# A change to a kernel

A Trainium2 kernel in raw Bass. Each change is traced through the code before it is run; then its result is given, and at the end why.

## The inputs

From the reference program:

~~~python
D_MODEL = 1024
BATCH = 1
SEQ = 512
DEPTH = 2
HEAD_DIM = 64
N_ATTN_HEADS = 8
N_IDX_HEADS = 4
IDX_DIM = 64
TOPK_MAX = 256
POOL_WINDOWS = (2, 4, 8, 16)
N_POOL_GROUPS = 4
POOL_GROUP_DIM = 64
N_MEM_HEADS = 4
N_MEM = 256
D_FF = 2816
Q_BLOCK = 128
EPS = 1e-6
ATTN_W = N_ATTN_HEADS * HEAD_DIM
POOL_W = N_POOL_GROUPS * POOL_GROUP_DIM
MEM_W = N_MEM_HEADS * HEAD_DIM
D_MIX = ATTN_W + POOL_W + MEM_W
IN_SIZES = (ATTN_W, ATTN_W, ATTN_W, N_IDX_HEADS * IDX_DIM, IDX_DIM, N_IDX_HEADS, POOL_W, MEM_W)
IN_OFFSETS = tuple(sum(IN_SIZES[:i + 1]) for i in range(len(IN_SIZES) - 1))
D_IN = sum(IN_SIZES)
kernel_name = "hybrid_dsa_pool_memory_macaron"
_drawn_inputs = setup_inputs
def setup_inputs(seed: int = 0) -> dict:
    key = jax.random.key(seed)
    ks = jax.random.split(key, 24)
    f32 = jnp.float32
    def nrm(k, shape, fan_in):
        return jax.random.normal(k, shape, f32) * (fan_in ** -0.5)
    def gain(k, shape):
        return 1.0 + 0.02 * jax.random.normal(k, shape, f32)
    return {
        "x": jax.random.normal(ks[0], (BATCH, SEQ, D_MODEL), f32),
        "mem": jax.random.normal(ks[1], (BATCH, N_MEM, D_MODEL), f32),
        "ffn1_norm": gain(ks[2], (DEPTH, D_MODEL)),
        "ffn1_gate": nrm(ks[3], (DEPTH, D_MODEL, D_FF), D_MODEL),
        "ffn1_up": nrm(ks[4], (DEPTH, D_MODEL, D_FF), D_MODEL),
        "ffn1_down": nrm(ks[5], (DEPTH, D_FF, D_MODEL), D_FF),
        "mix_norm": gain(ks[6], (DEPTH, D_MODEL)),
        "mem_norm": gain(ks[7], (DEPTH, D_MODEL)),
        "w_in": nrm(ks[8], (DEPTH, D_MODEL, D_IN), D_MODEL),
        "q_norm": gain(ks[9], (DEPTH, HEAD_DIM)),
        "k_norm": gain(ks[10], (DEPTH, HEAD_DIM)),
        "w_pool": nrm(ks[11], (DEPTH, N_POOL_GROUPS, POOL_GROUP_DIM, POOL_GROUP_DIM), POOL_GROUP_DIM),
        "pool_scale": gain(ks[12], (DEPTH, POOL_W)),
        "w_mem_kv": nrm(ks[13], (DEPTH, D_MODEL, 2 * MEM_W), D_MODEL),
        "mq_norm": gain(ks[14], (DEPTH, HEAD_DIM)),
        "mk_norm": gain(ks[15], (DEPTH, HEAD_DIM)),
        "w_out": nrm(ks[16], (DEPTH, D_MIX, D_MODEL), D_MIX),
        "ffn2_norm": gain(ks[17], (DEPTH, D_MODEL)),
        "ffn2_gate": nrm(ks[18], (DEPTH, D_MODEL, D_FF), D_MODEL),
        "ffn2_up": nrm(ks[19], (DEPTH, D_MODEL, D_FF), D_MODEL),
        "ffn2_down": nrm(ks[20], (DEPTH, D_FF, D_MODEL), D_FF),
    }
def setup_inputs(seed=0):
    import zlib
    import numpy as np
    out = dict(_drawn_inputs(seed))
    spreads = {}
    factors = {'ffn1_norm': 3.304,
     'mix_norm': 2.688,
     'mem_norm': 8.0,
     'q_norm': 8.0,
     'k_norm': 8.0,
     'pool_scale': 4.439,
     'mq_norm': 8.0,
     'mk_norm': 8.0,
     'ffn2_norm': 4.679}
    for name, (base, spread) in spreads.items():
        noise = np.random.default_rng([zlib.crc32(name.encode()), seed]).standard_normal(out[name].shape)
        drawn = base * np.exp(spread * noise) if base else spread * noise
        out[name] = __import__('jax').numpy.asarray(drawn.astype(out[name].dtype))
    for name, factor in factors.items():
        out[name] = (out[name] * factor).astype(out[name].dtype)
    return out
~~~

## The kernel

This version passes the check below. Parts that the changes do not touch are left out, as marked.

~~~python
import concourse.bass as bass
from concourse import mybir
P = 128
D = 1024
T = 512
LAYERS = 2
HD = 64
HEADS = 8
IDX_HEADS = 4
MEM_HEADS = 4
MEM = 256
FF = 2816
TOPK = min(256, T // 4)
WINDOWS = (2, 4, 8, 16)
EPS = 1e-6
DC = D // P
TT = T // P
MT = MEM // P
FC = FF // P
SLOT = DC * P
RING = 4
MIX_SLOTS = (("iq", 2), ("ik", 1), ("iw", 1), ("av", 4), ("aq", 4), ("ak", 4), ("mq", 2), ("pu", 2),
             ("mk", 2), ("mv", 2), ("out", 8))
FFN_SLOTS = 2 * FC + FC
MIX_BASE = {}
_at = FFN_SLOTS
for _name, _n in MIX_SLOTS:
    MIX_BASE[_name] = _at
    _at += _n
FFN_BASE = (0, _at)
SLOTS = _at + FFN_SLOTS
assert SLOTS % RING == 0
G_FFN1, G_MIX, G_FFN2, G_MEM = 0, DC, 2 * DC, 3 * DC
G_Q, G_K, G_MQ, G_MK, G_POOL = (4 * DC + i for i in range(5))
PARAMS = 4 * DC + 4 + 2
ZT = HEADS // 2 * 2 + MEM_HEADS // 2
NORMED = ZT + MEM_HEADS // 2
Z_ROWS = 2 * ZT
MK_ROW = 32
MK_ROWS = 2 * (NORMED - ZT)
NROW = MK_ROW + MK_ROWS
C_ID = 0
C_ONES = C_ID + P
C_BLOCK = C_ONES + P
C_CAUSAL = C_BLOCK + P
C_SEL = C_CAUSAL + T
C_SEL_MK = C_SEL + ZT * Z_ROWS
C_INV = C_SEL_MK + (NORMED - ZT) * MK_ROWS
C_INVW = C_INV + 2 * 16
C_EPS = C_INVW + 2
CONSTS = C_EPS + 1
X_PARTS = 4
NEG = -1e30
TAKEN = -3e38
ROUNDS = TOPK // 8
FIRST_ROUNDS = ROUNDS - ZT
UNITS_PER_TILE = HEADS + MEM_HEADS
UNITS = TT * UNITS_PER_TILE
POOL_UNITS = (28, 31)
LAG = 3
OUT_ROUND_UNITS = (9, 11, 21, 23)
OUT_ORDER = [4, 5, 0, 1, 2, 3, 6, 7]
FILL = {UNITS - 1: 0, UNITS: 1, UNITS + 1: 4, UNITS + LAG - 1: 2, UNITS + LAG: 3}
ORDER = [0, 1, 2, 3, 4, 5, 6, 7, 8, 9, "mk"]
NORM_ORDER = [0, 4, 1, 5, 2, 6, 3, 7, 8, 9, 10, 11]
NORM_EARLY = 8
POOL_CHAIN = 14
ROUND_CHAIN = 2 * (TT - 1)
DVE_CHAIN = 104
def build(nc, x_t, mem_t, weights, pool_w, params, consts, spreads, out):
    f32, f32r = mybir.dt.float32, mybir.dt.float32r
    ALU, ACT = mybir.AluOpType, mybir.ActivationFunctionType
    ds = bass.ds
    base = -(-nc.sbuf_base // 64) * 64
    tile_b = T * 4
    def place(name, cols, at, dt=f32, parts=P):
        return nc.alloc_sbuf_tensor_at(name, [parts, cols], dt, offset=at)
    cursor = [base]
    def new(name, cols, dt=f32, parts=P):
        at = cursor[0]
        cursor[0] += -(-cols * 4 // 64) * 64
        return place(name, cols, at, dt, parts)
    x = new("x", DC * T)
    h_at = cursor[0]
    h_hi = new("h_hi", DC * T, f32r)
    h_lo = new("h_lo", DC * T, f32r)
    raw = new("raw", RING * SLOT)
    w_hi = new("w_hi", RING * SLOT, f32r)
    w_lo = new("w_lo", RING * SLOT, f32r)
    a_hi_at = cursor[0]
    a_hi = new("a_hi", FC * T, f32r)
    a_lo_at = cursor[0]
    a_lo = new("a_lo", FC * T, f32r)
    r = new("r", T)
    t1 = new("t1", 2 * T)
    t2 = new("t2", 2 * T)
    const = new("const", CONSTS)
    par = new("par", LAYERS * PARAMS)
    wpool = new("wpool", 2 * P)
    cols = new("cols", TT + TT * IDX_HEADS)
    rmem_col = new("rmem_col", MT)
    spread = new("spread", NORMED * P, f32r, NROW)
    assert cursor[0] <= nc.sbuf_usable_end, cursor[0]
    y_hi, y_lo = a_hi, a_lo
    m_hi = a_hi[:, 8 * T:8 * T + DC * MEM]
    m_lo = a_lo[:, 8 * T:8 * T + DC * MEM]
    z = place("z", ZT * T, a_hi_at + 12 * tile_b)
    mem = place("mem", DC * MEM, a_hi_at)
    u = place("u", 2 * T, a_hi_at + 4 * tile_b)
    wa = place("wa", T, a_hi_at + 11 * tile_b)
    wb = place("wb", T, a_lo_at + 11 * tile_b)
    idx = place("idx", 3 * T, a_lo_at)
    iw = place("iw", T, a_lo_at + 3 * tile_b)
    idx_hi = place("idx_hi", 3 * T, a_hi_at + 12 * tile_b, f32r)
    idx_lo = place("idx_lo", 3 * T, a_hi_at + 15 * tile_b, f32r)
    hrms = place("hrms", T, a_lo_at, parts=NROW)
    hr_hi, hr_lo = (a_lo[0:NROW, i * T:(i + 1) * T] for i in (6, 7))
    spread_in = place("spread_in", NORMED * P, a_hi_at + 4 * tile_b, parts=NROW)
    v = place("v", TT * T, a_lo_at + 12 * tile_b)
    mk = place("mk", 2 * MEM, a_lo_at + 16 * tile_b)
    mv = place("mv", MT * MEM, a_lo_at + 17 * tile_b)
# ... lines 122 to 125 left out
    negmax, rowsum, rinv = (
        place(name, UNITS, small + (MEM + i * UNITS) * 4)
        for i, name in enumerate(("negmax", "rowsum", "rinv")))
    top8 = place("top8", 8 * TT, small + (MEM + 3 * UNITS) * 4)
    sq = place("sq", DC * T, a_lo_at + 14 * tile_b)
    zn_hi = [h_hi[:, j * T:(j + 1) * T] for j in range(8)] + \
# ... lines 132 to 141 left out
    bank = [nc.alloc_psum_tensor(f"bank{i}", [P, 512], f32) for i in range(8)]
    logit_bank = [bank[0], bank[1], bank[4]]
    def chunk(t, j, n=T, size=None):
        return t[:, j * n:j * n + (size or n)]
    def con(at, n=1, parts=P):
        return const[0:parts, at:at + n]
    def sem(name):
        return nc.alloc_semaphore(name)
# ... lines 150 to 208 left out
    ypool_hi = sem("ypool_hi")
    ypool_lo = sem("ypool_lo")
    logit_done = sem("logit_done")
    lm_ready = sem("lm_ready")
# ... lines 213 to 218 left out
    pv_done = sem("pv_done")
    y_ready = sem("y_ready")
    yt_hi = sem("yt_hi")
    yt_lo = sem("yt_lo")
    dve_chain = sem("dve_chain")
    pool_chain = sem("pool_chain")
    ACC = 7
    ACC_BASE = (0, FC * ACC, FC * ACC + 8 * ACC)
    ACC_LAYER = ACC * (2 * FC + 8)
    def unit(n):
        s, h = divmod(n, UNITS_PER_TILE)
        i = TT - 1 - s
        is_mem = h >= HEADS
        return i, (h - HEADS if is_mem else h), is_mem, (MT if is_mem else i + 1)
    def group_end(g):
        s, is_mem = divmod(g, 2)
        return s * UNITS_PER_TILE + (UNITS_PER_TILE if is_mem else HEADS)
    group_after = {group_end(g): g for g in range(2 * TT)}
    def y_bank(g):
        return bank[6 if g % 2 else 5]
    def spread_bank(k):
        return bank[k % 3 if k < NORM_EARLY else (7, 6)[k % 2]]
    def query_tile(g):
        return TT - 1 - g // 2
    passed = sem("passed")
    def wait_apart(eng, s, value):
        eng.wait_ge(s, value)
        eng.sem_inc(passed, 1)
    def on_vector(n):
        return n % 2 == 1
    def group_start(g):
        return group_end(g) - (MEM_HEADS if g % 2 else HEADS)
    def copy_pt(eng, copy, l, n):
        blocks = unit(n)[3]
        eng.wait_ge(ptp_done, l * UNITS + (n + 1))
        if n >= 2:
            eng.wait_ge(pv_done, l * UNITS + (n - 1))
        copy(pt[n % 2][:, 0:blocks * P], bank[2 + n % 2][:, 0:blocks * P])\
            .then_inc(pt_ready[n % 2], 1)
    def head_rms(j):
        return (slice(0, Z_ROWS), T) if j < ZT else (slice(MK_ROW, NROW), MEM)
    with nc.Block() as block:
        @block.sync
        def _(sp):
            def load(n, pos, first=False):
                if not first:
                    sp.wait_ge(w_ready, n + (1 - RING))
                src = weights[ds(n, 1), :, :].rearrange("a p n -> (a p) n")
                sp.dma_start(raw[:, pos * SLOT:(pos + 1) * SLOT], src).then_inc(w_loaded[pos], 16)
# ... lines 268 to 287 left out
        def _(pool):
            G = nc.gpsimd
            steps = [0]
            def rest(l, n):
                pos = n[1] % RING
                s = slice(pos * SLOT, (pos + 1) * SLOT)
                pool.wait_ge(w_hi_done, l * SLOTS + n[0] + (n[1] + 1))
                G.tensor_tensor(out=w_lo[:, s], in0=raw[:, s], in1=w_hi[:, s].bitcast(f32),
                                op=ALU.subtract).then_inc(w_ready, 1)
            def step(l, ins):
                steps[0] += 1
                ins.then_inc(pool_chain, 1)
                pool.wait_ge(pool_chain, l * POOL_CHAIN + steps[0])
# ... lines 301 to 304 left out
                    def shifted_sum(p0, dst, src, by):
                        G.tensor_tensor(out=dst[p0:P, by:T], in0=src[p0:P, by:T],
                                        in1=src[p0:P, 0:T - by], op=ALU.add)
                        step(l, G.tensor_copy(dst[p0:P, 0:by], src[p0:P, 0:by]))
# ... lines 309 to 345 left out
        def _(pe):
            def mm(out_, lhsT, rhs, start=True, stop=True):
                return nc.tensor.matmul(out_, lhsT, rhs, start=start, stop=stop, skip_group_check=True)
            def passes(out_, w, act, start, stop):
                (whi, wlo), (ahi, alo) = w, act
                mm(out_, whi, ahi, start, False)
                mm(out_, whi, alo, False, False)
                return mm(out_, wlo, ahi, False, stop)
            def weight(pos, at, n=P):
                s = slice(pos * SLOT + at, pos * SLOT + at + n)
                return w_hi[:, s], w_lo[:, s]
            def pair(hi, lo, at, n=T):
                return hi[:, at:at + n], lo[:, at:at + n]
            def project_first(l, ph, n):
                for i in range(2):
                    pe.wait_ge(w_ready, l * SLOTS + (n + i + 1))
                    for part in range(2):
                        for k in range(DC):
                            if i == 0 and part == 0:
                                pe.wait_ge(hi_ready, (l * 3 + ph) * DC + (k + 1))
                            mm(bank[i][:, :], weight((n + i) % RING, k * P)[part], chunk(h_hi, k),
                               part == 0 and k == 0, False)
                for i in range(2):
                    for k in range(DC):
                        if i == 0:
                            pe.wait_ge(lo_ready, (l * 3 + ph) * DC + (k + 1))
                        last = mm(bank[i][:, :], weight((n + i) % RING, k * P)[0], chunk(h_lo, k),
                                  False, k == DC - 1)
                    last.then_inc(slot_done, 1)
            def project(l, n, to, hi, lo, width=T):
                pe.wait_ge(w_ready, l * SLOTS + (n + 1))
                for k in range(DC):
                    last = passes(to, weight(n % RING, k * P), pair(hi, lo, k * width, width),
                                  k == 0, k == DC - 1)
                last.then_inc(slot_done, 1)
            def token_sums(l, ph):
                pe.wait_ge(consts_loaded, 16)
                pe.wait_ge(ssq_ready, l * 3 + (ph + 1))
                mm(bank[4][:, :], con(C_ONES, P), chunk(sq, 0)).then_inc(sum_done, 1)
            def accumulate(pos, hi, lo, start, stop, banks=range(DC), at=0):
                for i, j in enumerate(banks):
                    last = passes(bank[j][:, :], weight(pos, j * P), (hi, lo), start, stop)
                    if at + i < ACC:
                        last.then_inc(acc_done, 1)
                    else:
                        last.then_inc(slot_done, 1)
            def ffn(l, e):
                ph, ffn_at = 2 * e, FFN_BASE[e]
                def gate_up(f, half):
                    n = ffn_at + 2 * half
                    pe.wait_ge(gu_free, (l * 2 + e) * FC + (f + (half + 1)))
                    at = l * SLOTS + ffn_at + f * 2 + 2 * half
                    for up in range(2):
                        pos = (n + up) % RING
                        pe.wait_ge(w_ready, at + (up + 1))
                        for k in range(DC):
                            last = passes(bank[2 * half + up][:, :], weight(pos, k * P),
                                          pair(h_hi, h_lo, k * T), k == 0, k == DC - 1)
                        last.then_inc(slot_done, 1)
# ... lines 405 to 412 left out
                def down(f, off, start=False, stop=False, **part):
                    at = l * SLOTS + down_at + f + off
                    pe.wait_ge(w_ready, at + 1)
                    pe.wait_ge(a_lo_ready, (l * 2 + e) * FC + (f + (off + 1)))
                    fo = f * T + off * T
                    pos = (down_at + off + (f if isinstance(f, int) else 0)) % RING
                    accumulate(pos, a_hi[:, ds(fo, T)], a_lo[:, ds(fo, T)], start, stop, **part)
# ... lines 420 to 429 left out
            def mix(l):
                def at(name, i=0):
                    return MIX_BASE[name] + i
                def heads_sum(j):
                    pe.wait_ge(zsq_ready, l * (ZT + 1) + (j + 1))
                    if ORDER[j] == "mk":
                        for i in range(2):
                            last = mm(bank[6][MK_ROW:NROW, 0:MEM],
                                      con(C_SEL_MK + i * MK_ROWS, MK_ROWS),
                                      t1[:, (j % 2) * T + i * MEM:(j % 2) * T + (i + 1) * MEM],
                                      i == 0, i == 1)
                    else:
                        last = mm(bank[6][0:Z_ROWS, :], con(C_SEL + ORDER[j] * Z_ROWS, Z_ROWS),
                                  chunk(t1, j % 2), j == 0, j == ZT - 1)
                    last.then_inc(zsum_done, 1)
# ... lines 445 to 449 left out
                def project_v(s):
                    n = at("av", s)
                    pe.wait_ge(w_ready, l * SLOTS + (n + 1))
                    for half in range(2):
                        k = 2 * s + half
                        whi, wlo = weight(n % RING, half * T, T)
                        for i in range(TT):
                            hhi, hlo = pair(h_hi, h_lo, k * T + i * P, P)
                            last = passes(bank[4 + i][:, :], (hhi, hlo), (whi, wlo),
                                          k == 0, k == DC - 1)
                    last.then_inc(slot_done, 1)
# ... lines 461 to 463 left out
                for i in range(TT):
                    mm(bank[3][:, i:i + 1], r[0:1, i * P:(i + 1) * P], con(C_ONES, 1, 1))
                for i in range(TT):
                    last = mm(bank[3][:, TT + 4 * i:TT + 4 * i + 4], iw[0:4, i * P:(i + 1) * P],
                              con(C_ID, 4, 4))
                last.then_inc(cols_done, 1)
# ... lines 470 to 484 left out
                pe.wait_ge(mssq_ready, l + 1)
                mm(bank[2][:, 0:MEM], con(C_ONES, P), sq[:, 0:MEM]).then_inc(msum_done, 1)
                def project_z(t, name, i):
                    if t < 6:
                        pe.wait_ge(relu_ready, (l + 1) * 12)
                    elif t == 6:
                        pe.wait_ge(mrms_ready, l + 1)
                    elif t == 7:
                        pe.wait_ge(cols_ready, l + 1)
                    else:
                        pe.wait_ge(proj_ready, l * 17 + (t - 3))
                    project(l, at(name, i), bank[t % 4][:, :], h_hi, h_lo)
# ... lines 497 to 505 left out
                for i in range(MT):
                    last = mm(bank[7][:, i:i + 1], rmem[0:1, i * P:(i + 1) * P], con(C_ONES, 1, 1))
                last.then_inc(mcols_done, 1)
                project_z(12, "mq", 0)
                heads_sum(6)
                project_z(13, "mq", 1)
                heads_sum(7)
                project_z(14, "pu", 0)
                heads_sum(8)
                heads_sum(9)
                project_z(15, "pu", 1)
                def spread_rms(k):
                    j = NORM_ORDER[k]
                    if k == 0:
                        pe.wait_ge(spread_ready, l + 1)
                        pe.wait_ge(hr_lo_ready, l * 2 + 1)
                    if k < 3:
                        pe.wait_ge(proj_ready, l * 17 + (13 + k))
                    elif k < NORM_EARLY:
                        pe.wait_ge(zn_ready, l * NORMED + (k - 2))
                    elif k == NORM_EARLY:
                        pe.wait_ge(mcols_ready, l + 1)
                    elif k == NORM_EARLY + 1:
                        pe.wait_ge(hrms_ready, (l + 1) * 2)
                    else:
                        pe.wait_ge(zn_ready, l * NORMED + (k - 1))
                    if j == ZT:
                        pe.wait_ge(hr_lo_ready, l * 2 + 2)
                    rows, n = head_rms(j)
                    to = spread_bank(k)[:, 0:n]
                    mm(to, spread[rows, j * P:(j + 1) * P], hr_hi[rows, 0:n], True, False)
                    mm(to, spread[rows, j * P:(j + 1) * P], hr_lo[rows, 0:n], False, True)\
                        .then_inc(spread_done, 1)
                spread_rms(0)
                spread_rms(1)
                pe.wait_ge(m_lo_ready, l + 1)
                project(l, at("mk", 0), bank[4][:, 0:MEM], m_hi, m_lo, MEM)
                spread_rms(2)
                spread_rms(3)
                spread_rms(4)
                project(l, at("mk", 1), bank[4][:, MEM:2 * MEM], m_hi, m_lo, MEM)
                spread_rms(5)
                spread_rms(6)
                pe.wait_ge(w_ready, l * SLOTS + (at("mv") + 2))
                for i in range(MT):
                    for k in range(DC):
                        s, q = divmod(k, 4)
                        last = passes(bank[5][:, i * MEM:(i + 1) * MEM],
                                      pair(m_hi, m_lo, k * MEM + i * P, P),
                                      weight(at("mv", s) % RING, q * MEM, MEM), k == 0, k == DC - 1)
                        if i == MT - 1 and q == 3:
                            last.then_inc(slot_done, 1)
                    if i == 0:
                        spread_rms(7)
                        heads_sum(10)
                pools_after = max(g for n, g in group_after.items() if n + 2 < POOL_UNITS[0])
                def pool_map(i):
                    pe.wait_ge(pool_w_loaded, (l + 1) * 16)
                    pe.wait_ge(pooled_ready, l * 2 + (i + 1))
                    if i == 0:
                        pe.wait_ge(rt_ready, l * 2 * TT + (pools_after + 1))
                    else:
                        pe.wait_ge(ypool_lo, l * 2 + 1)
                    mm(bank[7][:, :], chunk(wpool, i, P),
                       chunk(u, i)).then_inc(pool_done, 1)
                pe.wait_ge(zn_ready, l * NORMED + NORM_EARLY)
                pe.wait_ge(proj_ready, (l + 1) * 17)
                def out_chunk(k, banks=range(DC), done=0):
                    n, c = at("out", k), OUT_ORDER[k]
                    if done < ACC:
                        pe.wait_ge(w_ready, l * SLOTS + (n + 1))
                    accumulate(n % RING, chunk(y_hi, c), chunk(y_lo, c), k == 0, k == DC - 1,
                               banks, done)
                def fill(b):
                    if b == 0:
                        pe.wait_ge(ypool_lo, (l + 1) * 2)
                    if b in (0, 1, 4):
                        pe.wait_ge(lm_ready, l * UNITS + (UNITS - 2 + (0, 1, 4).index(b)))
                    else:
                        pe.wait_ge(pt_ready[b % 2], (l + 1) * (UNITS // 2))
                    at_fill = list(FILL.values()).index(b)
                    out_chunk(0, [b], at_fill)
                    out_chunk(1, [b], at_fill)
                def logits(n):
                    i, h, is_mem, blocks = unit(n)
                    if n >= 3:
                        pe.wait_ge(lm_ready, l * UNITS + (n - 2))
                    p0, j = HD * (h % 2), h // 2
                    qt, kt = (8 + j, 10 + j) if is_mem else (j, 4 + j)
                    if i == TT - 1:
                        pe.wait_ge(zlo_ready, l * NORMED + (NORM_ORDER.index(kt) + 1))
                    q = [t[qt][p0:p0 + HD, i * P:(i + 1) * P] for t in (zn_hi, zn_lo)]
                    k = [t[kt][p0:p0 + HD, 0:blocks * P] for t in (zn_hi, zn_lo)]
                    passes(logit_bank[n % 3][:, 0:blocks * P], q, k, True, True)\
                        .then_inc(logit_done, 1)
                def transpose_p(n):
                    i, h, is_mem, blocks = unit(n)
                    pe.wait_ge(p_ready, l * UNITS + (n + 1))
                    if n >= 2:
                        pe.wait_ge(pt_ready[n % 2], l * (UNITS // 2) + n // 2)
                    for b in range(blocks):
                        last = nc.tensor.transpose(bank[2 + n % 2][:, b * P:(b + 1) * P],
                                                   prob[n % 4][:, b * P:(b + 1) * P], con(C_ID, P))
                    last.then_inc(ptp_done, 1)
                def times_v(n):
                    i, h, is_mem, blocks = unit(n)
                    pe.wait_ge(pt_ready[n % 2], l * (UNITS // 2) + (n // 2 + 1))
                    g = 2 * (TT - 1 - i) + is_mem
                    if h == 0 and g >= 2:
                        pe.wait_ge(y_ready, l * 2 * TT + (g - 1))
                    if n == 0:
                        pe.wait_ge(mv_ready, (l + 1) * MT)
                    if g == 1 and h == 0:
                        pe.wait_ge(zn_ready, (l + 1) * NORMED)
                    p0, j = HD * (h % 2), h // 2
                    for b in range(blocks):
                        val = mv[:, b * MEM + h * HD:b * MEM + (h + 1) * HD] if is_mem else \
                            v[:, b * T + h * HD:b * T + (h + 1) * HD]
                        last = mm(y_bank(g)[p0:p0 + HD, j * P:(j + 1) * P], val,
                                  pt[n % 2][:, b * P:(b + 1) * P], b == 0, b == blocks - 1)
                    last.then_inc(pv_done, 1)
                def spread_sums(g):
                    pe.wait_ge(rinv_ready, l * 2 * TT + (g + 1))
                    if g >= 1:
                        pe.wait_ge(rt_ready, l * 2 * TT + g)
                    if g > pools_after:
                        pe.wait_ge(ypool_lo, (l + 1) * 2)
                    for at_n in range(group_start(g), group_end(g)):
                        j, h = divmod(at_n - group_start(g), 2)
                        last = mm(bank[7][h * HD:(h + 1) * HD, j * P:(j + 1) * P],
                                  rinv[:, at_n:at_n + 1].broadcast_to([P, HD]), con(C_ID, P))
                    last.then_inc(rt_done, 1)
                for n in range(UNITS + LAG + 1):
                    if n in POOL_UNITS:
                        pool_map(POOL_UNITS.index(n))
                    if n < UNITS:
                        logits(n)
                    if NORM_EARLY + n < NORMED:
                        spread_rms(NORM_EARLY + n)
                    if n - 2 in group_after:
                        spread_sums(group_after[n - 2])
                    if 0 <= n - LAG < UNITS:
                        transpose_p(n - LAG)
                    if n in FILL:
                        fill(FILL[n])
                    if 0 <= n - LAG - 1 < UNITS:
                        times_v(n - LAG - 1)
                pe.wait_ge(yt_lo, l * 2 * TT + (2 * TT - 1))
                out_chunk(0, [5], len(FILL))
                out_chunk(1, [5], len(FILL))
                free = list(FILL.values()) + [5]
                out_chunk(2, free)
                pe.wait_ge(yt_lo, (l + 1) * 2 * TT)
                for k in range(3):
                    out_chunk(k, [6, 7], len(free))
                for k in range(3, DC):
                    out_chunk(k)
            pe.sem_inc(slot_done, RING)
            with pe.Fori(0, LAYERS) as l:
                ffn(l, 0)
                mix(l)
                ffn(l, 1)
        @block.scalar
        def _(act):
            def prepare(l, ph, gain, last_slot):
                for j in range(DC):
                    act.wait_ge(x_new, (l * 3 + ph) * DC + (j + 1))
                    nc.scalar.activation(chunk(h_hi, j), chunk(x, j), ACT.Copy,
                                         scale=par[:, ds(l * PARAMS + (gain + j), 1)])\
                        .then_inc(hi_ready, 1)
                if ph == 0:
                    for n in range(2 - RING, -1):
                        round_ahead(l, n)
                round_ahead(l, last_slot)
                for half in range(2):
                    s = slice(half * 4 * T, (half + 1) * 4 * T)
                    nc.scalar.activation(sq[:, s], x[:, s], ACT.Square).then_inc(sq_ready, 1)
            def root(l, ph):
                act.wait_ge(consts_loaded, 16)
                act.wait_ge(sum_done, l * 3 + (ph + 1))
                nc.scalar.activation(r[:, :], bank[4][:, :], ACT.Sqrt, bias=con(C_EPS),
                                     scale=1.0 / D).then_inc(rms_ready, 1)
            def round_ahead(l, n, off=0):
                pos = (n + RING) % RING
                s = slice(pos * SLOT, (pos + 1) * SLOT)
                act.wait_ge(slot_done, l * SLOTS + off + (n + RING + 1))
                act.wait_ge(w_loaded[pos], 16 * (SLOTS // RING) * l + off * (16 // RING)
                            + 16 * ((n + RING) // RING + 1))
                nc.scalar.activation(w_hi[:, s], raw[:, s], ACT.Copy).then_inc(w_hi_done, 1)
            def ffn(l, e):
                at = FFN_BASE[e]
                prepare(l, 2 * e, (G_FFN1, G_FFN2)[e], at - 1)
                root(l, 2 * e)
                with act.Fori(0, FC // 2) as i:
                    f = i * 2
                    for half in range(2):
# ... lines 702 to 708 left out
                        nc.scalar.activation(a_hi[:, ds(f * T + half * T, T)], chunk(t2, half),
                                             ACT.Copy).then_inc(a_hi_ready, 1)
                down = at + 2 * FC
                with act.Fori(0, (FC - 1) // RING) as i:
# ... lines 713 to 717 left out
            def mix(l):
                prepare(l, 1, G_MIX, MIX_BASE["iq"] - 1)
                round_ahead(l, MIX_BASE["iq"])
                act.dma_start(mem[:, :], mem_t[:, :]).then_inc(mem_loaded, 16)
                act.dma_start(wpool[:, :], pool_w[ds(l, 1), :, :].rearrange("a p n -> (a p) n"))\
                    .then_inc(pool_w_loaded, 16)
                act.dma_start(spread_in[:, :], spreads[:, :]).then_inc(spread_loaded, 16)
# ... lines 725 to 727 left out
                for j in range(DC):
                    s = slice(j * MEM, (j + 1) * MEM)
                    nc.scalar.activation(m_hi[:, s], mem[:, s], ACT.Copy,
                                         scale=par[:, ds(l * PARAMS + (G_MEM + j), 1)])\
                        .then_inc(m_hi_ready, 1)
                round_ahead(l, MIX_BASE["ik"])
                nc.scalar.activation(sq[:, 0:DC * MEM], mem[:, :], ACT.Square).then_inc(msq_ready, 1)
                for j in range(3):
                    act.wait_ge(proj_ready, l * 17 + (j + 1))
                    nc.scalar.activation(chunk(idx_hi, j), chunk(idx, j), ACT.Copy)\
                        .then_inc(idx_hi_ready, 1)
                round_ahead(l, MIX_BASE["iw"])
# ... lines 740 to 747 left out
                        nc.scalar.activation(chunk(t2, n % 2, T, (i + 1) * P), bank[n % 2][:, 0:(i + 1) * P],
                                             ACT.Relu, scale=HD ** -0.5 * IDX_HEADS ** -0.5)\
                            .then_inc(relu_ready, 1)
                        n += 1
                act.wait_ge(spread_loaded, (l + 1) * 16)
                nc.scalar.activation(spread[:, :], spread_in[:, :], ACT.Copy).then_inc(spread_ready, 1)
                round_ahead(l, MIX_BASE["av"] + 2)
                round_ahead(l, MIX_BASE["av"] + 3)
                act.wait_ge(msum_done, l + 1)
                nc.scalar.activation(rmem[:, :], bank[2][:, 0:MEM], ACT.Sqrt, bias=con(C_EPS),
                                     scale=1.0 / D).then_inc(mrms_ready, 1)
                act.wait_ge(cols_ready, l + 1)
                for i in range(TT):
                    nc.scalar.activation(chunk(v, i), bank[4 + i][:, :], ACT.Copy,
                                         scale=cols[:, i:i + 1]).then_inc(v_ready, 1)
                def squares(j):
                    act.wait_ge(proj_ready, l * 17 + (5 + j if j < ZT else 17))
                    if j >= 2:
                        act.wait_ge(zsum_done, l * (ZT + 1) + (j - 1))
                    src = mk[:, :] if ORDER[j] == "mk" else chunk(z, ORDER[j])
                    nc.scalar.activation(chunk(t1, j % 2), src, ACT.Square).then_inc(zsq_ready, 1)
                def split_hi(k):
                    j = NORM_ORDER[k]
                    act.wait_ge(zn_ready, l * NORMED + (k + 1))
                    t = chunk(z, j) if j < ZT else chunk(mk, j - ZT, MEM)
                    nc.scalar.activation(zn_hi[j], t, ACT.Copy).then_inc(zhi_ready, 1)
                def head_root(stage):
                    rows, n = head_rms(stage * ZT)
                    act.wait_ge(zsum_done, l * (ZT + 1) + (ZT + stage))
                    nc.scalar.activation(hrms[rows, 0:n], bank[6][rows, 0:n], ACT.Sqrt,
                                         bias=const[rows, C_EPS:C_EPS + 1],
                                         scale=1.0 / HD).then_inc(hrms_ready, 1)
                def head_hi(stage):
                    rows, n = head_rms(stage * ZT)
                    act.wait_ge(hinv_ready, l * 2 + (stage + 1))
                    nc.scalar.activation(hr_hi[rows, 0:n], hrms[rows, 0:n], ACT.Copy)\
                        .then_inc(hr_hi_ready, 1)
                for j in range(ZT):
                    round_ahead(l, MIX_BASE["aq"] + j)
                    squares(j)
                round_ahead(l, MIX_BASE["pu"])
                head_root(0)
                head_hi(0)
                round_ahead(l, MIX_BASE["pu"] + 1)
                for k in range(5):
                    split_hi(k)
                squares(ZT)
                for k in range(5, NORM_EARLY):
                    split_hi(k)
                head_root(1)
                act.wait_ge(slot_done, l * SLOTS + (RING + MIX_BASE["mv"] + 2))
                act.wait_ge(mcols_ready, l + 1)
                for i in range(MT):
                    nc.scalar.activation(chunk(mv, i, MEM), chunk(bank[5], i, MEM), ACT.Copy,
                                         scale=rmem_col[:, i:i + 1]).then_inc(mv_ready, 1)
                head_hi(1)
                def pool_hi(i):
                    act.wait_ge(pool_done, l * 2 + (i + 1))
                    nc.scalar.activation(chunk(y_hi, 4 + i), bank[7][:, :], ACT.Copy,
                                         scale=par[:, ds(l * PARAMS + (G_POOL + i), 1)])\
                        .then_inc(ypool_hi, 1)
                def act_copy(to, src):
                    return nc.scalar.activation(to, src, ACT.Copy)
                def exps(n):
                    i, h, is_mem, blocks = unit(n)
                    act.wait_ge(lm_ready, l * UNITS + (n + 1))
                    if n >= 4:
                        act.wait_ge(ptp_done, l * UNITS + (n - 3))
                    nc.scalar.activation(prob[n % 4][:, 0:blocks * P], chunk(t2, n % 2, T, blocks * P),
                                         ACT.Exp, bias=negmax[:, n:n + 1], scale=-1.0,
                                         accum_out=rowsum[:, n:n + 1]).then_inc(p_ready, 1)
                def copy_rt(g):
                    act.wait_ge(rt_done, l * 2 * TT + (g + 1))
                    if g >= 1:
                        act.wait_ge(y_ready, l * 2 * TT + g)
                    c = (group_end(g) - group_start(g)) // 2 * P
                    nc.scalar.activation(rt[:, 0:c], bank[7][:, 0:c], ACT.Copy).then_inc(rt_ready, 1)
                def split_y(g):
                    i, is_mem = query_tile(g), g % 2
                    n = 2 if is_mem else 4
                    y = y_hi[:, (6 if is_mem else 0) * T:(8 if is_mem else 4) * T]
                    act.wait_ge(y_ready, l * 2 * TT + (g + 1))
                    nc.scalar.activation(y.rearrange("p (c t) -> p c t", t=T)[:, :, i * P:(i + 1) * P],
                                         yt[:, 0:n * P].rearrange("p (c t) -> p c t", t=P),
                                         ACT.Copy).then_inc(yt_hi, 1)
                for n in range(UNITS + LAG + 2):
                    if 0 <= n - LAG < UNITS and not on_vector(n - LAG):
                        copy_pt(act, act_copy, l, n - LAG)
                    if n < UNITS:
                        exps(n)
                    if NORM_EARLY + n < NORMED:
                        split_hi(NORM_EARLY + n)
                    if n in OUT_ROUND_UNITS:
                        round_ahead(l, MIX_BASE["out"] - RING + OUT_ROUND_UNITS.index(n))
                    if n - 1 in POOL_UNITS:
                        pool_hi(POOL_UNITS.index(n - 1))
                    if n - 2 in group_after:
                        copy_rt(group_after[n - 2])
                    if n - LAG - 1 in group_after:
                        split_y(group_after[n - LAG - 1])
                for k in range(DC - 1):
                    round_ahead(l, MIX_BASE["out"] + k)
            act.wait_ge(params_loaded, 16)
            round_ahead(0, -RING)
            round_ahead(0, 1 - RING)
            with act.Fori(0, LAYERS) as l:
                ffn(l, 0)
                mix(l)
                ffn(l, 1)
        @block.vector
        def _(dve):
            V = nc.vector
            links = [0]
            def link(l, ins):
                links[0] += 1
                ins.then_inc(dve_chain, 1)
                dve.wait_ge(dve_chain, l * DVE_CHAIN + links[0])
# ... lines 865 to 877 left out
            def invert(l, ph):
                dve.wait_ge(rms_ready, l * 3 + (ph + 1))
                V.reciprocal(r[:, :], r[:, :]).then_inc(r_ready, 1)
                wait_apart(dve, r_ready, l * 3 + (ph + 1))
            def update(l, ph, acc_at, slot_at, scale):
                for j in range(DC):
                    if j < ACC:
                        dve.wait_ge(acc_done, l * ACC_LAYER + (acc_at + j + 1))
                    else:
                        dve.wait_ge(slot_done, l * SLOTS + (RING + slot_at))
                    V.scalar_tensor_tensor(out=chunk(x, j), in0=bank[j][:, :], scalar=scale,
                                           in1=chunk(x, j), op0=ALU.mult, op1=ALU.add)\
                        .then_inc(x_new, 1)
# ... lines 891 to 914 left out
            def mix(l):
                prepare(l, 1, G_MIX)
                invert(l, 1)
                def evacuate(j, slot, out_, in_, rr):
                    dve.wait_ge(slot_done, l * SLOTS + (RING + slot + 1))
                    V.tensor_tensor(out=out_, in0=in_, in1=rr, op=ALU.mult).then_inc(proj_ready, 1)
# ... lines 921 to 957 left out
                def take_largest(before):
                    tiles = [(score[:, score_at[i]:score_at[i] + (i + 1) * P],
                              top8[:, 8 * i:8 * (i + 1)]) for i in range(TT - 1, 0, -1)]
                    for k, (s, top) in enumerate(tiles):
                        wait_apart(dve, dve_chain, before + (k - len(tiles) + 1))
                        V.max(top, s).then_inc(dve_chain, 1)
                    for k, (s, top) in enumerate(tiles):
                        wait_apart(dve, dve_chain, before + (k + 1))
                        V.match_replace(s, top, s, TAKEN).then_inc(dve_chain, 1)
                with dve.Fori(0, FIRST_ROUNDS) as q:
                    take_largest(l * DVE_CHAIN + q * ROUND_CHAIN + links[0])
                links[0] += ROUND_CHAIN * FIRST_ROUNDS
                dve.wait_ge(mrms_ready, l + 1)
                V.reciprocal(rmem[:, :], rmem[:, :]).then_inc(rmem_ready, 1)
                for j in range(ZT):
                    tile = ORDER[j]
                    name, i = ("aq", "ak", "mq")[tile // 4], tile % 4
                    evacuate(4 + j, MIX_BASE[name] + i, chunk(z, tile), bank[tile % 4][:, :],
                             r[:, :])
                    take_largest(l * DVE_CHAIN + links[0])
                    links[0] += ROUND_CHAIN
                dve.wait_ge(mcols_done, l + 1)
                V.tensor_copy(rmem_col[:, :], bank[7][:, 0:MT]).then_inc(mcols_ready, 1)
                evacuate(14, MIX_BASE["pu"], chunk(u, 0), bank[2][:, :], r[:, :])
                def head_inverse(stage):
                    rows, n = head_rms(stage * ZT)
                    dve.wait_ge(hrms_ready, l * 2 + (stage + 1))
                    V.reciprocal(hrms[rows, 0:n], hrms[rows, 0:n]).then_inc(hinv_ready, 1)
                def head_lo(stage):
                    rows, n = head_rms(stage * ZT)
                    dve.wait_ge(hr_hi_ready, l * 2 + (stage + 1))
                    V.tensor_tensor(out=hr_lo[rows, 0:n], in0=hrms[rows, 0:n],
                                    in1=hr_hi[rows, 0:n].bitcast(f32),
                                    op=ALU.subtract).then_inc(hr_lo_ready, 1)
                def normalise(k):
                    j = NORM_ORDER[k]
                    gain = ([G_Q] * 4 + [G_K] * 4 + [G_MQ] * 2 + [G_MK] * 2)[j]
                    dve.wait_ge(spread_done, l * NORMED + (k + 1))
                    t = chunk(z, j) if j < ZT else chunk(mk, j - ZT, MEM)
                    V.scalar_tensor_tensor(out=t, in0=t, scalar=par[:, ds(l * PARAMS + gain, 1)],
                                           in1=spread_bank(k)[:, 0:head_rms(j)[1]], op0=ALU.mult,
                                           op1=ALU.mult).then_inc(zn_ready, 1)
                head_inverse(0)
                dve.wait_ge(dve_chain, l * DVE_CHAIN + links[0])
                V.tensor_scalar(score[:, :], score[:, :], TAKEN, NEG, ALU.not_equal,
                                ALU.mult).then_inc(bias_ready, 1)
                head_lo(0)
                evacuate(15, MIX_BASE["pu"] + 1, chunk(u, 1), bank[3][:, :], r[:, :])
                for k in range(5):
                    normalise(k)
                dve.wait_ge(slot_done, l * SLOTS + (RING + MIX_BASE["mk"] + 2))
                dve.wait_ge(rmem_ready, l + 1)
                for i in range(2):
                    last = V.tensor_tensor(out=chunk(mk, i, MEM), in0=chunk(bank[4], i, MEM),
                                           in1=rmem[:, :], op=ALU.mult)
                last.then_inc(proj_ready, 1)
                for k in range(5, NORM_EARLY):
                    normalise(k)
                head_inverse(1)
                head_lo(1)
                dve.wait_ge(bias_ready, l + 1)
                def pool_lo(i):
                    dve.wait_ge(ypool_hi, l * 2 + (i + 1))
                    V.scalar_tensor_tensor(out=chunk(y_lo, 4 + i), in0=bank[7][:, :],
                                           scalar=par[:, ds(l * PARAMS + (G_POOL + i), 1)],
                                           in1=chunk(y_hi, 4 + i).bitcast(f32), op0=ALU.mult,
                                           op1=ALU.subtract).then_inc(ypool_lo, 1)
                def mask_and_max(n):
                    i, h, is_mem, blocks = unit(n)
                    if is_mem:
                        bias = con(C_CAUSAL, MEM)
                    elif i == 0:
                        bias = con(C_CAUSAL + T - P, P)
                    else:
                        bias = score[:, score_at[i]:score_at[i] + blocks * P]
                    if n >= 2:
                        dve.wait_ge(p_ready, l * UNITS + (n - 1))
                    wait_apart(dve, logit_done, l * UNITS + (n + 1))
                    V.tensor_tensor_reduce(out=chunk(t2, n % 2, T, blocks * P),
                                           in0=logit_bank[n % 3][:, 0:blocks * P], in1=bias,
                                           scale=-HD ** -0.5, scalar=-TAKEN, op0=ALU.add, op1=ALU.min,
                                           accum_out=negmax[:, n:n + 1]).then_inc(lm_ready, 1)
                def invert_sums(g):
                    units = slice(group_start(g), group_end(g))
                    dve.wait_ge(p_ready, l * UNITS + group_end(g))
                    V.reciprocal(rinv[:, units], rowsum[:, units]).then_inc(rinv_ready, 1)
                def over_sums(g):
                    dve.wait_ge(pv_done, l * UNITS + group_end(g))
                    dve.wait_ge(rt_ready, l * 2 * TT + (g + 1))
                    if g >= 1:
                        dve.wait_ge(yt_lo, l * 2 * TT + g)
                    c = (group_end(g) - group_start(g)) // 2 * P
                    V.tensor_tensor(out=yt[:, 0:c], in0=y_bank(g)[:, 0:c], in1=rt[:, 0:c],
                                    op=ALU.mult).then_inc(y_ready, 1)
                def split_y(g):
                    i, is_mem = query_tile(g), g % 2
                    n = 2 if is_mem else 4
                    lo, hi = (t[:, (6 if is_mem else 0) * T:(8 if is_mem else 4) * T]
                              .rearrange("p (c t) -> p c t", t=T)[:, :, i * P:(i + 1) * P]
                              for t in (y_lo, y_hi))
                    dve.wait_ge(yt_hi, l * 2 * TT + (g + 1))
                    V.tensor_tensor(out=lo, in0=yt[:, 0:n * P].rearrange("p (c t) -> p c t", t=P),
                                    in1=hi.bitcast(f32), op=ALU.subtract).then_inc(yt_lo, 1)
                for n in range(UNITS + LAG + 3):
                    if n < UNITS:
                        mask_and_max(n)
                    if 0 <= n - LAG < UNITS and on_vector(n - LAG):
                        copy_pt(dve, V.tensor_copy, l, n - LAG)
                    if n in group_after:
                        invert_sums(group_after[n])
                    if n - LAG - 1 in group_after:
                        over_sums(group_after[n - LAG - 1])
                    if NORM_EARLY + n < NORMED:
                        normalise(NORM_EARLY + n)
                    if n - 1 in POOL_UNITS:
                        pool_lo(POOL_UNITS.index(n - 1))
                    if n - LAG - 2 in group_after:
                        split_y(group_after[n - LAG - 2])
                update(l, 1, ACC_BASE[1] + ACC * (DC - 1), MIX_BASE["out"] + DC, 1.0)
            dve.wait_ge(params_loaded, 16)
            for q in range(X_PARTS):
                dve.wait_ge(x_loaded[q], 16)
# ... lines 1080 to 1107 left out
def _spread():
    import numpy as np
    c = np.zeros((NROW, NORMED * P), np.float32)
    for head in range(2 * NORMED):
        row = head if head < Z_ROWS else MK_ROW + head - Z_ROWS
        c[row, head * HD:(head + 1) * HD] = 1
    return c
def _by_output(w, n):
    return w.reshape(DC, P, n, P).transpose(2, 1, 0, 3).reshape(n, P, SLOT)
def _weight_stream(a, l):
    import numpy as np
    def ffn(gate, up, down):
        gu = np.stack([_by_output(gate, FC), _by_output(up, FC)], 1).reshape(2 * FC, P, SLOT)
        return [gu, down.reshape(FC, P, SLOT)]
    def by_tokens(w, chunks):
        return w.reshape(DC // chunks, chunks, P, -1).transpose(0, 2, 1, 3).reshape(-1, P, SLOT)
# ... lines 1124 to 1135 left out
def kernel(**inputs):
# ... lines 1137 to 1140 left out
    def transposed(m):
        return m.reshape(-1, DC, P).transpose(2, 1, 0).reshape(P, -1)
# ... lines 1143 to 1165 left out
    for name, v in data.items():
        arrays[name] = np.ascontiguousarray(v)
        args.append(nc.dram_tensor(name, arrays[name].shape, mybir.dt.from_np(arrays[name].dtype),
                                   kind="ExternalInput").ap())
    out = nc.dram_tensor("out_t", (P, DC * T), mybir.dt.float32, kind="ExternalOutput").ap()
# ... lines 1171 to 1175 left out
~~~

## The check

Each version is built for the chip and then run in the instruction-level simulator with its race detector on. The run must end, and the outputs must be finite and agree with the reference within bounds. A version can fail by a data race, a semaphore race, a deadlock, NaN or inf, wrong values, a read of memory that it has not written, or a refusal by the build. The simulator fills memory that was never written with NaN and refuses most reads of bytes that still belong to an earlier tile. The race detector takes semaphore waits and drains, with what follows from them, as order. Queue order serves between TensorE's matmuls and transposes, except in the row-tile case below; on another engine it does not order a compute instruction's write after an earlier compute instruction's read, whatever the distance. It also counts as data races, when nothing orders them, two engines on one PSUM bank and 32-partition quadrant, reads included; two matmuls from different row tiles of one tiling mode into one bank and quadrant; and two Pool instructions in which different Q7 cores both read or both write the same 16 partitions, the cores being counted from each operand's start partition. A wait on an engine's compute instruction covers its earlier compute instructions. Most reads of SBUF or PSUM bytes last written under another tensor's name are refused, padding included.

## Change 1, to the kernel above

~~~diff
--- before.py
+++ after.py
@@ -57,10 +57,10 @@
 UNITS_PER_TILE = HEADS + MEM_HEADS
 UNITS = TT * UNITS_PER_TILE
 POOL_UNITS = (28, 31)
-LAG = 3
+LAG = 2
 OUT_ROUND_UNITS = (9, 11, 21, 23)
 OUT_ORDER = [4, 5, 0, 1, 2, 3, 6, 7]
-FILL = {UNITS - 1: 0, UNITS: 1, UNITS + 1: 4, UNITS + LAG - 1: 2, UNITS + LAG: 3}
+FILL = {UNITS - 1: 0, UNITS: 1, UNITS + 1: 4, UNITS + 2: 2, UNITS + 3: 3}
 ORDER = [0, 1, 2, 3, 4, 5, 6, 7, 8, 9, "mk"]
 NORM_ORDER = [0, 4, 1, 5, 2, 6, 3, 7, 8, 9, 10, 11]
 NORM_EARLY = 8
~~~

### Trace

1. The diff has two hunks.
 - `LAG = 3` becomes `LAG = 2`. It moves `transpose_p`, `times_v`, `copy_pt`, `over_sums` and both `split_y` one trip earlier, and shortens the PE, ACT and DVE loops by one trip. Touched: `prob`, `pt`, `yt`, `rt`, banks 2, 3, 5, 6, and `ptp_done`, `pt_ready`, `pv_done`, `y_ready`, `yt_hi`, `yt_lo`.
 - `FILL` had keys `UNITS + LAG - 1` and `UNITS + LAG`; they become `UNITS + 2` and `UNITS + 3`. Touched: banks 0, 1, 4, 2, 3 in `out_chunk(0)` and `out_chunk(1)`, and `acc_done`.

2. Values: UNITS = 4 * 12 = 48. FILL = {47: 0, 48: 1, 49: 4, 50: 2, 51: 3}, numerically as before. Group ends are 8, 12, 20, 24, 32, 36, 44, 48.

3. First trips at LAG 2. PE trip 2 runs `transpose_p(0)` into bank 2 after `p_ready` 1; trip 3 runs `transpose_p(1)`, then `times_v(0)`. Could bank 2 or 3 still be read by an earlier user? Before the loop PE waits `zn_ready` 8 (normalise 2 and 5 read bank 2) and `proj_ready` 17 (the last bank 3 evacuation). Closed by those waits.

4. Does DVE trip 3 deadlock, with `copy_pt(1)` now ahead of `normalise(11)`? It needs `transpose_p(1)` on PE trip 3, behind `spread_rms(11)`, which needs `zn_ready` 10, given by `normalise(9)` on DVE trip 1. No cycle. ACT trip 2 `copy_pt(0)` needs PE trip 2, whose `spread_rms(10)` needs `normalise(8)` on DVE trip 0. No cycle.

5. Middle trip, group 2 ending at 20. PE trip 22 runs `spread_sums(2)`, which needs `rinv_ready` from DVE trip 20, and ends with `times_v(19)`. ACT trip 22 does `copy_rt(2)`. DVE trip 23 does `over_sums(2)` after `pv_done` 20 and `rt_ready` 3. ACT trip 23 `split_y` waits for `y_ready` 3, DVE trip 24 for `yt_hi` 3. Each producer's trip is reachable.

6. Buffer reuse: `exps(n)` waits `ptp_done` n-3 before rewriting `prob[n % 4]`; `copy_pt` waits `pv_done` n-1; `transpose_p` waits `pt_ready` of unit n-2; `times_v` waits `y_ready` before reusing bank 5 or 6. These counts name units, not LAG, so the shorter lag leaves them valid. Pool trips 28 and 31 carry no LAG.

7. Tails. ACT runs `range(52)`: its last `split_y` is at trip 51, included. DVE runs `range(53)`: its last `split_y` is at trip 52, included. PE runs `for n in range(UNITS + LAG + 1)`, now `range(51)`, trips 0 to 50: `transpose_p(47)` at 49, `times_v(47)` and `spread_sums(7)` at 50. Are all FILL keys reached? 47, 48, 49 and 50 are; 51 is not. `if n in FILL: fill(FILL[n])` therefore never calls `fill(3)`.

8. Consequence in data: `free = list(FILL.values()) + [5]` is [0, 1, 4, 2, 3, 5], so `out_chunk(2, free)` still writes bank 3, with start `k == 0` false. Chunks 0 and 1 are missing there, and it follows transposes of probabilities; the PSUM page of the Trainium skill says a matmul without the first flag adds where the written bit is set. Bank 3's result is wrong. Does that write race with DVE reading bank 3 in `copy_pt(47)`? `times_v(47)` waits `pt_ready[1]` at 24 per layer first, so it does not.

9. Consequence in counts: the missing `fill(3)` has `at_fill` 4, below ACC = 7, so its two `accumulate` calls would each give one `acc_done`. Output projection normally gives 8 * 7 = 56; now 54. `ACC_BASE[1]` is 22 * 7 = 154, so in layer 0 `acc_done` stops at 208. `update(l, 1, ...)` waits 154 + 49 + j + 1: 204 to 208 for j = 0 to 4, 209 for j = 5.

10. Are chunks 0 to 4 read too early? The eighth chunk finishes bank j at 202 + j, so 204 + j is later still. No race.

11. Can anything else raise `acc_done` to 209? Only the second FFN's `down`. Its body is partly left out, but its printed `project_first` waits `hi_ready` for each chunk k; ACT's `prepare` gives that after `x_new` of chunk j. `x_new` for chunk 5 comes only after DVE passes 209. PE waits on ACT, ACT on DVE, DVE on PE: a closed circle.

12. Ranking: the wrong sums in bank 3 are real, but the run cannot reach an output comparison, since the circle in step 11 holds on every schedule in layer 0. No earlier race or cycle showed in steps 3 to 6. The forecast is a hang.

Verdict before the run: it deadlocks (chance of passing: 2 in 100).

### Result

The version deadlocked.

~~~text
DeadlockException: Deadlock detected!
simulate(): machine quiescent with 9 timeline(s) still parked — deadlock:
  Core 0: ACT waits for DVE, DVE waits for PE, PE waits for ACT.
  The program has branches, so an instruction said to be still to come may never run.
  Core 0: ACT is stuck at I-6795 (FusedRegOps, just before kernel.py:673): x_new (Sem117) is 21 and must be >= 22. DVE I-5220 (TensorScalarPtr, kernel.py:888) adds 1 on each pass of its loop, and DVE is stuck in that loop at I-6470; 23 more instructions would add to it.
  Core 0: DVE is stuck at I-6470 (TensorScalarPtr, kernel.py:888): acc_done (Sem107) is 208 and must be >= 209. PE I-704 (Matmult, kernel.py:348) adds 1 on each pass of its loop, and PE is stuck in that loop at I-3053; 193 more instructions would add to it.
  Core 0: PE is stuck at I-3053 (Matmult, kernel.py:348): hi_ready (Sem118) is 21 and must be >= 22. ACT I-3692 (Activation, kernel.py:673) adds 1 on each pass of its loop, and ACT is stuck in that loop at I-6795; 23 more instructions would add to it.
  Core 0: PL is stuck at I-384 (TensorTensor, kernel.py:295): w_hi_done (Sem104) is 101 and must be >= 102. ACT I-3773 (Activation, kernel.py:694) adds 1 on each pass of its loop, and ACT is stuck in that loop at I-6795; 51 more instructions would add to it.
  Co
~~~

## Trying a fix

Steps 7 to 11 found it. The message's DVE line shows `acc_done` at 208 against 209, the ACT line `x_new` and the PE line `hi_ready`, each at 21 against 22: step 11's circle. The repair tried here makes the PE loop reach FILL key 51.

~~~diff
--- before.py
+++ after.py
@@ -636,5 +636,5 @@
                                   rinv[:, at_n:at_n + 1].broadcast_to([P, HD]), con(C_ID, P))
                     last.then_inc(rt_done, 1)
-                for n in range(UNITS + LAG + 1):
+                for n in range(max(UNITS + LAG, *FILL) + 1):
                     if n in POOL_UNITS:
                         pool_map(POOL_UNITS.index(n))
~~~

The PE loop now has 52 trips. Trip 51 runs only `fill(3)`: `transpose_p(49)`, `times_v(48)` and `spread_sums` are excluded by their conditions. Its wait for `pt_ready[1]` at 24 puts both chunks after the copy out of bank 3. The two missing increments restore 56, and `acc_done` reaches 210. The remaining risk is an overlap of `pt`, `prob`, `yt` or `rt` in left-out placement lines, exposed by the earlier copies; the waits printed look sufficient. Chance of passing: 90 in 100.

The patched version passed the check.

The pass confirms that reaching key 51 restores the missing matmuls and increments, and that the left-out placements admit `LAG = 2`. It says nothing of a chip, where the patched version was not run. The patch cures the fault and adds no wait. It gives up only the PE loop's shortening by one trip; the earlier stages keep their new trips. Calling `fill(3)` after the loop, before the first `yt_lo` wait, would be another place.

## Why change 1 failed

Every wait count must be met by increments actually issued; the rule comes from the code. Before the change the last two keys of `FILL` were written with `LAG`, and the last, `UNITS + LAG`, was by construction the last trip of `range(UNITS + LAG + 1)`. Fixed keys broke that tie.

A chip would be harmed too: the same waits can never be met, by the code. That is not run.

The trace in hindsight. Step 7 decided it; steps 9 and 11 turned the skipped entry into the reported counts and circle.

Step 1 miscounts: the diff has one hunk, in which two lines are changed. Nothing later rests on it.

Step 3 is false in one label: "`proj_ready` 17 (the last bank 3 evacuation)". `evacuate(15, ...)` from `bank[3]` gives the 16th increment; the 17th is the `mk` evacuation from `bank[4]`. The wait for 17 still covers it.

Step 11 rested on the partly left-out `ffn` for what PE meets next; the message confirmed it.

The second fault, bank 3 without chunks 0 and 1 or a `start`, never reached a comparison with the reference in the failing version. The patched version does not have it, since `fill(3)` runs there.

To carry over. When a lag constant sets a loop's trip count, check that every key of a table looked up by trip number is still reached, then recount the semaphore increments that a skipped entry would have given.
